# A change to a kernel

A Trainium2 kernel in raw Bass. Each change is traced through the code before it is run; then its result is given, and at the end why.

## The inputs

From the reference program:

~~~python
D_MODEL = 1024
BATCH = 1
SEQ = 128
DEPTH = 4
DEC_BATCH = 1
DEC_SEQ = 256
PAST_LEN = 128
GRID_W = 64
N_MIXERS = 3
N_ATTN_LAYERS = (DEPTH + 2) // 3
N_CONV_LAYERS = (DEPTH + 1) // 3
N_HGRN_LAYERS = DEPTH // 3
N_MOD = 9
N_NORMS = 6
D_FF = 2816
FFN_RES = 0.5
ATTN_HEADS = 16
ATTN_KV_HEADS = 4
ATTN_GROUPS = ATTN_HEADS // ATTN_KV_HEADS
HEAD_DIM = 64
ATTN_DIM = ATTN_HEADS * HEAD_DIM
WINDOW = 128
BLOCK = 128
ATTN_SCALE = HEAD_DIM ** -0.5
ROPE_BASE = 10000.0
ROPE_PAIRS_PER_AXIS = HEAD_DIM // 4
CONV_WIDTH = 3
HGRN_HEADS = 8
HGRN_DK = 128
HGRN_DV = D_MODEL // HGRN_HEADS
HGRN_FD = HGRN_HEADS * HGRN_DK
CHUNK = 16
EPS = 1e-6
kernel_name = 'hybrid_diffusion_prefix_trunk_step'
_drawn_inputs = setup_inputs
def setup_inputs(seed: int = 0) -> dict:
    key = jax.random.key(seed)
    ks = jax.random.split(key, 24)
    nrm = lambda k, shape, s: jax.random.normal(k, shape, jnp.float32) * s
    D = D_MODEL
    qkv_dim = ATTN_DIM + 2 * ATTN_KV_HEADS * HEAD_DIM
    return {
        'x_prompt': nrm(ks[0], (BATCH, SEQ, D), 1.0),
        'x_sample': nrm(ks[1], (DEC_BATCH, DEC_SEQ, D), 1.0),
        'cache_k': nrm(ks[2], (DEC_BATCH, N_ATTN_LAYERS, PAST_LEN, ATTN_KV_HEADS, HEAD_DIM), 1.0),
        'cache_v': nrm(ks[3], (DEC_BATCH, N_ATTN_LAYERS, PAST_LEN, ATTN_KV_HEADS, HEAD_DIM), 1.0),
        'state_hgrn': nrm(ks[4], (DEC_BATCH, N_HGRN_LAYERS, 2, HGRN_HEADS, HGRN_DK, HGRN_DV), 0.5),
        'c': nrm(ks[5], (DEC_BATCH, D), 1.0),
        'c_ctx': nrm(ks[6], (D,), 1.0),
        'w_ada': nrm(ks[7], (DEPTH, D, N_MOD * D), 0.5 * D ** -0.5),
        'b_ada': nrm(ks[8], (DEPTH, N_MOD * D), 0.01),
        'norm_g': 1.0 + nrm(ks[9], (DEPTH, N_NORMS, D), 0.05),
        'w_ffn_in': nrm(ks[10], (DEPTH, 2, D, 2 * D_FF), D ** -0.5),
        'w_ffn_out': nrm(ks[11], (DEPTH, 2, D_FF, D), D_FF ** -0.5),
        'w_attn_qkv': nrm(ks[12], (N_ATTN_LAYERS, D, qkv_dim), D ** -0.5),
        'w_attn_o': nrm(ks[13], (N_ATTN_LAYERS, ATTN_DIM, D), ATTN_DIM ** -0.5),
        'attn_sink': nrm(ks[14], (N_ATTN_LAYERS, ATTN_HEADS), 1.0),
        'w_conv_in': nrm(ks[15], (N_CONV_LAYERS, D, 3 * D), D ** -0.5),
        'conv_w': nrm(ks[16], (N_CONV_LAYERS, CONV_WIDTH, D), CONV_WIDTH ** -0.5),
        'conv_b': nrm(ks[17], (N_CONV_LAYERS, D), 0.01),
        'w_conv_out': nrm(ks[18], (N_CONV_LAYERS, D, D), D ** -0.5),
        'w_hgrn_in': nrm(ks[19], (N_HGRN_LAYERS, D, 3 * HGRN_FD + 2 * D), D ** -0.5),
        'hgrn_lb': nrm(ks[20], (2, DEPTH, HGRN_FD), 1.0),
        'hgrn_norm_g': 1.0 + nrm(ks[21], (N_HGRN_LAYERS, HGRN_DV), 0.05),
        'w_hgrn_out': nrm(ks[22], (N_HGRN_LAYERS, D, D), D ** -0.5),
    }
def setup_inputs(seed=0):
    import zlib
    import numpy as np
    out = dict(_drawn_inputs(seed))
    spreads = {}
    factors = {'state_hgrn': 8.0, 'attn_sink': 8.0, 'conv_b': 22.205, 'hgrn_norm_g': 17.066}
    for name, (base, spread) in spreads.items():
        noise = np.random.default_rng([zlib.crc32(name.encode()), seed]).standard_normal(out[name].shape)
        drawn = base * np.exp(spread * noise) if base else spread * noise
        out[name] = jnp.asarray(drawn.astype(out[name].dtype))
    for name, factor in factors.items():
        out[name] = (out[name] * factor).astype(out[name].dtype)
    return out
~~~

## The kernel

This version passes the check below. Parts that the changes do not touch are left out, as marked.

~~~python
from contextlib import ExitStack
import numpy as np
import concourse.bass as bass
from concourse import mybir
F32 = mybir.dt.float32
F32R = mybir.dt.float32r
I32 = mybir.dt.int32
ALU = mybir.AluOpType
ACT = mybir.ActivationFunctionType
AX_X = mybir.AxisListType.X
P = 128
D = 1024
DC = D // P
TP, TS = 128, 256
T = TP + TS
NT = T // P
# ... lines 17 to 29 left out
LEVELS = 7
CREDIT = 4
RAW, RING, H2 = 4, 6, 4
# ... lines 33 to 69 left out
    for lv in range(5):
# ... lines 71 to 81 left out
def build(nc, ins, outs, n_sub=12):
# ... lines 83 to 112 left out
    def hgrn_column(p):
        kind, head = hgrn_block(p)
        return HGRN_COLUMNS.index(kind) * D + head * P
    def mixer_blocks(s):
# ... lines 117 to 119 left out
        elif sub_kind[s] == "conv":
# ... lines 121 to 129 left out
    for s in range(N_SUB):
# ... lines 131 to 133 left out
        for ph in mine:
            ph.block0, ph.use0 = at, list(uses)
            at += 4 * ph.groups
            if ph.kind != "qkv":
                uses = [u + (ph.groups if ph.kind != "hgrn" else
                             sum(hgrn_bank(p) == j for p in range(4 * ph.groups))) for j, u in enumerate(uses)]
# ... lines 140 to 156 left out
        return {f + 1: u for f, u in sums_of(s).items()}
    def slabs_at(s, f):
        u0, u1 = units_of[s]
# ... lines 160 to 166 stand in the diff
                direct_units.append(u)
                continue
            for k in range(DC):
# ... lines 170 to 172 left out
    def ada_src(u, k):
        return W["w_ada"][u // N_MOD, k * P:(k + 1) * P, (u % N_MOD) * D:(u % N_MOD + 1) * D]
# ... lines 175 to 180 left out
    def place(name, shape, dt, offset=None):
        size = int(np.prod(shape[1:])) * 4
        size = (size + 31) // 32 * 32
        if offset is None:
# ... lines 185 to 200 left out
    h_hi = place("h_hi", [P, DC, T], F32R)
# ... lines 202 to 204 left out
    w_hi = place("w_hi", [P, RING, D], F32R)
    w_lo = place("w_lo", [P, RING, D], F32R)
# ... lines 207 to 246 left out
    psum = [psum_stack.enter_context(nc.psum_tensor(f"bank{n}", [P, 512], F32)) for n in range(8)]
# ... lines 248 to 251 left out
    w_hi_made, w_lo_made, block_done = sem("w_hi_made"), sem("w_lo_made"), sem("block_done")
# ... lines 253 to 255 left out
    ada_first_in = [sem(f"ada_first_in{n}") for n in range(2 * DC)]
    fold_made, sums_made = sem("fold_made"), sem("sums_made")
    ada_used, rows_copied, rows_made = sem("ada_used"), sem("rows_copied"), sem("rows_made")
    ada_turned, mods_made = sem("ada_turned"), sem("mods_made")
# ... lines 260 to 274 left out
    def need(eng, signal, n):
        if n > 0:
            eng.wait_ge(signal, n)
# ... lines 278 to 281 left out
    ada_first = [put(f"ada_first{n}", [P, D]) for n in range(2 * DC)]
# ... lines 283 to 335 left out
    LOW = 5
# ... lines 337 to 367 left out
    def evacuated(eng, s, p):
        bank = hgrn_bank(p)
        eng.wait_ge(bank_free[bank], phases[s][0].use0[bank] + hgrn_uses(p) + 2)
# ... lines 371 to 376 left out
    woven_made = per_slot("woven_made")
    k_init, v_turned, vt_copied = per_slot("k_init"), per_slot("v_turned"), per_slot("vt_copied")
    Q_STEPS, K_STEPS, T_STEPS, SCORE_STEPS = 2 + 2 * LEVELS + 2, 2 * LEVELS, LEVELS + 1, LEVELS + 1
    q_step, k_step, t_step, scr_done, merged = (
# ... lines 381 to 423 left out
    def pe_attn(pe, s, first_two, in_block, out_part, ada_half, ada_turn):
        mm = nc.tensor.matmul
        a, mi, b0 = attn_number(s), mixer_number(s), first_block[s]
# ... lines 427 to 453 left out
        def rotate(n):
# ... lines 455 to 462 left out
            mm(psum[rope_bank(n)][:, 0:TS], stat, qkv[:, src, TP:T], start=True, stop=True).then_inc(rope_rot, 1)
        def scores(j):
# ... lines 465 to 481 left out
            for x, half in enumerate(halves):
                mm(psum[2 * x][:, T:T + P], q[x][0], kd[half, g, 0:TP], start=True, stop=True).then_inc(score_done, 1)
# ... lines 484 to 518 left out
        def unit_half(u, half):
            def slab(n):
                pe.wait_ge(ada_first_in[half * (DC // 2) + n], 2 * 16)
# ... lines 522 to 524 left out
            else:
                pe.wait_ge(rows_copied, direct_units.index(u) + 1)
# ... lines 527 to 550 left out
        pe.wait_ge(mods_made, units_end[s])
# ... lines 552 to 580 left out
        a, mi, b0 = attn_number(s), mixer_number(s), first_block[s]
# ... lines 582 to 659 left out
        a, b0 = attn_number(s), first_block[s]
# ... lines 661 to 726 left out
    def gp_attn(gp, s):
        G = nc.gpsimd
        a, mi = attn_number(s), mixer_number(s)
        def cosine(n):
            kind, i = ROPE_ORDER[n]
            gp.wait_ge(rope_rot, ROPE * a + n + 1)
            if kind == "k":
                gp.wait_ge(k_dup_copied, KVH * a + i + 1)
            G.tensor_tensor(rope_dst(n), rope_dst(n), cos_t, ALU.mult).then_inc(rope_cos, 1)
        def low_part(c):
            gp.wait_ge(mix_hi_made, DC * mi + c + 1)
            G.tensor_tensor(o_lo[:, c, :], tmp[:, 2 + c % 2, :], o_hi[:, c, :].bitcast(F32),
                            ALU.subtract).then_inc(o_lo_made, 1)
        gp.wait_ge(attn_in, 16 * 5 * (a + 1))
# ... lines 741 to 786 left out
    def gp_mix(gp, ph, i):
        G = nc.gpsimd
        if ph.kind == "conv_g":
            for j in range(4):
                c = 4 * i + j
                gp.wait_ge(mix_hi_made, DC * mixer_number(ph.s) + c + 1)
# ... lines 793 to 810 left out
    def sp_hgrn_start(sp, s):
        sp.wait_ge(block_done, phases[s][0].block0 + 1)
        sp.dma_start(hg_mask[:, :, :].rearrange("p l q -> p (l q)"), ins["k_masks"]).then_inc(mask_in, 16)
        sp.wait_ge(mods_made, units_end[s])
# ... lines 815 to 832 left out
    def pe_hgrn(pe, s, first_two, in_block, out_part):
        mm = nc.tensor.matmul
        ph = phases[s][0]
        def diagonal(z, i):
# ... lines 837 to 839 left out
            for t in range(NT):
                for g in range(4):
                    rows = slice(t * P + 32 * g, t * P + 32 * g + 32)
                    for d in range(DIRS):
                        last = mm(psum[SCORE + z][32 * g:32 * g + 32, 32 * t:32 * t + 32], hg_kr[z][:, d, rows],
                                  hg_q[:, 2 * i + z, rows], start=(d == 0), stop=(d == 1), tile_position=(0, 32 * g))
            last.then_inc(scr_done[z], 1)
        def turn_v(z, i):
            evacuated(pe, s, SLOTS * i + 6 + z)
            need(pe, st_copied[z], i)
# ... lines 850 to 853 left out
        def level(z, i, lv):
            if lv < LOW:
                pe.wait_ge(woven_made[z], LOW * i + lv + 1)
            else:
                pe.wait_ge(k_step[z], K_STEPS * i + 2 * lv)
            pe.wait_ge(q_step[z], Q_STEPS * i + 2 + 2 * lv)
            if lv < LOW:
                b = 1 << lv
                if lv == 0:
                    pe.wait_ge(diag_copied[z], i + 1)
                need(pe, merged[z], LOW * i + lv)
                out = psum[SCORE + z][:, level_cols(lv)]
                for t in range(NT):
                    for g in range(4):
                        first = t * P + 32 * g
                        last = mm(out[32 * g:32 * g + 32, 32 * t:32 * t + 32], hg_m[z][:, first:first + 32],
                                  woven(hg_qp[z], first, 32, b), start=True, stop=True, tile_position=(0, 32 * g))
                last.then_inc(scr_done[z], 1)
                return
            b = 1 << lv
            need(pe, o_step[z], i)
            for t in range(NT):
                for n in range(P // b):
                    d = n % 2
                    m = n + 1 - 2 * d
                    last = mm(psum[OUT + z][n * b:(n + 1) * b, t * P + m * b:t * P + (m + 1) * b],
                              hg_kr[z][:, d, t * P + n * b:t * P + (n + 1) * b],
                              query(z, d)[:, t * P + m * b:t * P + (m + 1) * b],
                              start=True, stop=True, tile_position=(0, n * b))
            last.then_inc(scr_done[z], 1)
        def across(z, i):
            pe.wait_ge(k_step[z], K_STEPS * (i + 1))
            pe.wait_ge(q_step[z], Q_STEPS * i + 2 + 2 * LEVELS)
            pe.wait_ge(diag_copied[z], i + 1)
            pe.wait_ge(merged[z], LOW * (i + 1))
            for d in range(DIRS):
                mm(psum[SCORE + z][:, d * P:(d + 1) * P], hg_kr[z][:, d, (1 + d) * P:(2 + d) * P],
# ... lines 891 to 895 left out
        def end_state(z, i):
            pe.wait_ge(kt_copied[z], i + 1)
            vt = values_of(2 * i + z)
            for d in range(DIRS):
                last = mm(psum[BYTOKEN + z][:, d * P:(d + 1) * P], far_keys(2 * i + z)[:, d, :], vt[:, 0, :],
                          start=True, stop=True)
            last.then_inc(st_done[z], 1)
        def output(z, i):
# ... lines 904 to 908 left out
            mm(out[:, 0:P], vt[:, 0, :], sc[:, 0:P], start=True, stop=True)
            for d in range(DIRS):
                mm(out[:, P:T], hg_in[z][:, d, :], query(z, d)[:, P:T], start=(d == 0), stop=False,
                   skip_group_check=True)
            for t in range(1, NT):
                mm(out[:, t * P:(t + 1) * P], vt[:, t, :], sc[:, t * P:(t + 1) * P],
                   start=False, stop=False, skip_group_check=True)
                d = 2 - t
                last = mm(out[:, t * P:(t + 1) * P], vt[:, NT - t, :], x[:, d, :],
                          start=False, stop=True, skip_group_check=True)
            last.then_inc(o_done[z], 1)
        def norm_sums(z, i):
            pe.wait_ge(o_gated[z], i + 1)
            for t in range(NT):
                last = mm(psum[OUT + z][:, T + t:T + t + 1], hg_q[:, 2 * i + z, t * P:(t + 1) * P], ones[:, 0:1],
                          start=True, stop=True)
            last.then_inc(o_var[z], 1)
        def norm_spread(z, i):
            pe.wait_ge(o_dg_made[z], i + 1)
            mm(psum[OUT + z][:, 0:T], ones[:, :], hg_v[:, 2 * i + z, :], start=True, stop=True).then_inc(o_spread[z], 1)
        def step(i, k):
# ... lines 930 to 932 left out
            for z in range(2):
                if k < LEVELS:
                    level(z, i, k)
                elif k == LEVELS:
                    across(z, i)
                elif k == LEVELS + 1:
                    end_state(z, i)
            for z in range(2):
                if k == 0 and i > 0:
                    norm_sums(z, i - 1)
                elif k == 2 and i > 0:
                    norm_spread(z, i - 1)
                elif k == 3:
                    turn_v(z, i)
                elif k == LEVELS + 1:
                    output(z, i)
        for p in range(1, in_blocks[s]):
            if p == 1:
                first_two(s, (0, 1))
                pe.wait_ge(mods_made, units_end[s])
                continue
            bank = hgrn_bank(p)
            pe.wait_ge(bank_free[bank], ph.use0[bank] + hgrn_uses(p) + 1)
            in_block(ph.block0 + p, bank)
# ... lines 957 to 968 left out
        for c in range(DC - TAIL):
            out_part(c, (1, 2))
            for z in range(2):
                if c == 0:
                    norm_sums(z, last_pair)
                elif c == 1:
# ... lines 975 to 979 left out
    def act_hgrn(act, s, split):
# ... lines 981 to 983 left out
        act.wait_ge(mods_made, units_end[s])
        def evacuate(p):
            kind, h = hgrn_block(p)
            bank = hgrn_bank(p)
            act.wait_ge(block_done, ph.block0 + p + 1)
            if kind == "v":
                A(hg_v[:, h, :], psum[bank][:, 0:T], ACT.Copy).then_inc(bank_free[bank], 1)
            else:
                if p >= 2:
                    evacuated(act, s, p - 2)
                A(tmp[:, p % 2, :], psum[bank][:, 0:T], ACT.Sigmoid).then_inc(sig_made, 1)
        def keys(z, i):
            need(act, kr_turned[z], i)
# ... lines 997 to 1000 left out
        def weave(z, i, lv):
            if lv == 0:
# ... lines 1003 to 1008 stand in the diff
            act.wait_ge(scr_done[z], SCORE_STEPS * i + 1)
            need(act, s_copied[z], 5 * i)
# ... lines 1011 to 1015 left out
        def scores(z, i):
            sc = hg_q[:, 2 * i + z, :]
            act.wait_ge(scr_done[z], SCORE_STEPS * i + 1 + LEVELS)
            A(sc, psum[OUT + z][:, 0:T], ACT.Copy).then_inc(s_copied[z], 1)
            act.wait_ge(merged[z], LOW * (i + 1))
# ... lines 1021 to 1029 left out
        def end_state(z, i):
            act.wait_ge(st_done[z], i + 1)
            need(act, state_stored[z], 16 * i)
# ... lines 1033 to 1040 left out
        def step(i, k):
            for z in range(2):
                if k == 0:
                    diagonal(z, i)
                elif k == 3:
                    values(z, i)
                elif k == LEVELS - 1:
                    scores(z, i)
                elif k == LEVELS:
                    far(z, i)
                elif k == LEVELS + 1:
                    end_state(z, i)
                elif k == LEVELS + 2 and i + 1 < PAIRS:
                    keys(z, i + 1)
                    weave(z, i + 1, 0)
            for z in range(2):
                if k == LEVELS + 1 and i >= 0:
                    squares(z, i)
                elif k == 3 and i > 0:
                    high_part(z, i - 1)
        for p in range(in_blocks[s]):
# ... lines 1062 to 1066 left out
            split(ph.block0 + p + 6)
            i, k = slot_of(p)
            if i >= 0 and k < LOW - 1:
# ... lines 1070 to 1096 left out
    def dve_hgrn(dve, s, split):
# ... lines 1098 to 1100 left out
        def evacuate(p):
# ... lines 1102 to 1105 left out
            bank, sig, freed = psum[hgrn_bank(p)][:, 0:T], tmp[:, p % 2, :], bank_free[hgrn_bank(p)]
# ... lines 1107 to 1110 left out
            elif kind == "q":
                V.scalar_tensor_tensor(out=hg_q[:, h, :], in0=bank, scalar=P ** -0.5, in1=sig,
                                       op0=ALU.mult, op1=ALU.mult).then_inc(freed, 1)
            else:
                V.tensor_tensor(hg_g[:, h, :], bank, sig, ALU.mult).then_inc(freed, 1)
        def queries(z, i):
            need(dve, o_done[z], i)
# ... lines 1118 to 1121 left out
        def level(z, i, lv):
            h = 2 * i + z
            dve.wait_ge(scr_done[z], SCORE_STEPS * i + 2 + lv)
            dve.wait_ge(q_step[z], Q_STEPS * i + 2 + 2 * lv)
            if lv > 0:
                dve.wait_ge(t_step[z], T_STEPS * i + 1 + lv)
            for d in range(DIRS):
                part = halves(query(z, d), 1 << lv)[:, :, 1 - d]
                V.tensor_tensor(part, part, decay(z, d, h, lv, d), ALU.mult).then_inc(q_step[z], 1)
        def merge(z, i, lv):
            if lv == 0:
                dve.wait_ge(diag_copied[z], i + 1)
            need(dve, merged[z], LOW * i + lv)
# ... lines 1135 to 1137 left out
        def far(z, i):
            dve.wait_ge(kr_turned[z], i + 1)
            dve.wait_ge(t_step[z], T_STEPS * (i + 1))
# ... lines 1141 to 1166 left out
        def step(i, k):
# ... lines 1168 to 1170 left out
            for z in range(2):
                if k == 1 and i > 0:
                    norm_diagonal(z, i - 1)
                elif k == LEVELS:
                    far(z, i)
                elif k == LEVELS + 2 and i + 1 < PAIRS:
                    queries(z, i + 1)
            for z in range(2):
                if k < LEVELS:
                    level(z, i, k)
            for z in range(2):
                if k < LOW:
# ... lines 1183 to 1185 left out
                elif k == 2 and i > 0:
                    norm_output(z, i - 1)
        for p in range(in_blocks[s]):
# ... lines 1189 to 1197 left out
            split(ph.block0 + p + 6)
# ... lines 1199 to 1202 left out
            for z in range(2):
                make(z, last_pair)
    def gp_hgrn_core(gp, s):
# ... lines 1206 to 1218 stand in the diff
                                    ALU.mult).then_inc(t_step[z], 1)
            else:
                gp.wait_ge(t_step[z], T_STEPS * i + 1 + lv)
# ... lines 1222 to 1227 stand in the diff
        def norm_root(z, i):
            gp.wait_ge(var_read[z], i + 1)
            G.tensor_tensor(hg_r[z][:, 4:4 + NT], hg_r[z][:, 0:NT], m_half, ALU.pow).then_inc(root_made[z], 1)
        def low_part(z, i):
            h = 2 * i + z
            gp.wait_ge(mix_hi_made, DC * mi + h + 1)
            G.tensor_tensor(o_lo[:, h, :], tmp[:, 2 + z, :], o_hi[:, h, :].bitcast(F32),
                            ALU.subtract).then_inc(o_lo_made, 1)
        for i in range(PAIRS):
# ... lines 1237 to 1242 stand in the diff
                    elif lv == 3 and i > 0:
                        low_part(z, i - 1)
        for make in (norm_root, low_part):
# ... lines 1246 to 1263 left out
    def _(sp):
        def load_block(b):
            need(sp, w_lo_made, b - RAW + 1)
# ... lines 1267 to 1271 left out
        def load_ada(u, k):
# ... lines 1273 to 1276 left out
                sp.wait_ge(fold_made, 2 * (n - DC // 2 + 1))
            sp.dma_start(ada_raw[:, n % (DC // 2), :], ada_src(u, k)).then_inc(ada_landed[n % (DC // 2)], 16)
# ... lines 1279 to 1287 stand in the diff
            sp.dma_start(g_dram[s].rearrange("g c p -> p (g c)"), g_out[:, :, :].rearrange("p g c -> p (g c)"),
                         allow_slow_non_contiguous=True).then_inc(g_written, 16)
        def read_gains(s):
            sp.wait_ge(g_written, 16 * (s + 1))
            need(sp, og_made, 2 * NT * s)
            src = g_dram[s:s + 1].rearrange("s g c p -> s (g c p)").to_broadcast([P, 2 * D])
            sp.dma_start(g_rows[:, :, :].rearrange("p g d -> p (g d)"), src).then_inc(g_landed, 16)
        def sub_layer(s):
            b0 = first_block[s]
            slabs = {}
            if sub_kind[s] == "ffn":
                for f in range(FC):
                    for n, slab in enumerate(slabs_at(s, f)):
                        slabs.setdefault(at_a(f) + 3 + n, []).append(slab)
            for b in range(n_blocks(s)):
                if s > 0 or b >= 4:
                    load_block(b0 + b)
                for u, k in slabs.get(b, ()):
# ... lines 1306 to 1314 left out
                elif b == (3 if sub_kind[s] == "attn" else 12):
                    sp_core_start(sp, s)
                elif sub_kind[s] == "hgrn" and b % SLOTS == 4 and b > 2 * SLOTS:
# ... lines 1318 to 1326 left out
            if sub_kind[s] == "hgrn":
                for z in range(2):
                    sp.wait_ge(scr_done[z], SCORE_STEPS * (PAIRS - 1) + 1 + LOW)
            read_gains(s)
            if sub_kind[s] == "hgrn":
# ... lines 1332 to 1338 stand in the diff
                            (CB, 8, W["conv_b"].rearrange("l (r p) -> (l r) p", p=P)),
                            (CC, 8, W["c"].rearrange("b (r p) -> (b r) p", p=P)),
# ... lines 1341 to 1361 left out
    def _(pe):
        mm = nc.tensor.matmul
        def in_block(b, bank):
            pe.wait_ge(w_lo_made, b + 1)
            out = psum[bank][:, 0:T]
            for k in range(DC):
                wh = w_hi[:, b % RING, k * P:(k + 1) * P]
                wl = w_lo[:, b % RING, k * P:(k + 1) * P]
                mm(out, wh, h_hi[:, k, :], start=(k == 0), stop=False)
                mm(out, wh, h_lo[:, k, :], start=False, stop=False)
                last = mm(out, wl, h_hi[:, k, :], start=False, stop=(k == DC - 1))
            last.then_inc(block_done, 1)
        def first_blocks(s, banks):
            b0, n = first_block[s], 2 * NT * (s + 1)
            for pair in range(DC // 2):
                pe.wait_ge(h_low_made if pair < 2 else h_high_made, n - 1 + pair % 2)
                rest = slice(P, T)
                for j, bank in enumerate(banks):
                    if pair == 0:
                        pe.wait_ge(w_lo_made, b0 + j + 1)
                    for k in (2 * pair, 2 * pair + 1):
                        for w in (w_hi, w_lo):
                            mm(psum[bank][:, rest], w[:, (b0 + j) % RING, k * P:(k + 1) * P], h_hi[:, k, rest],
                               start=False, stop=False, skip_group_check=True)
            for half in (1, 0):
                pe.wait_ge(h_lo_made, (NT - 1) * (2 * (s + 1) - half))
                pe.wait_ge(h_lo_last, 2 * (s + 1) - half)
                for j, bank in enumerate(banks):
                    for k in range(4 * half, 4 * half + 4):
                        last = mm(psum[bank][:, 0:T], w_hi[:, (b0 + j) % RING, k * P:(k + 1) * P], h_lo[:, k, :],
                                  start=False, stop=(k == 3), skip_group_check=True)
                    if half == 0:
# ... lines 1394 to 1406 stand in the diff
            out = psum[2 * t + n][:, :]
            mm(out, hi[:, tokens(t)], w_hi[:, b % RING, columns(n)], start=opens, stop=False)
            mm(out, hi[:, tokens(t)], w_lo[:, b % RING, columns(n)], start=False, stop=False)
            return mm(out, lo[:, tokens(t)], w_hi[:, b % RING, columns(n)], start=False, stop=closes)
# ... lines 1411 to 1419 left out
        def out_block(s, c, b, tiles=range(NT)):
            pe.wait_ge(w_lo_made, b + 1)
# ... lines 1422 to 1435 left out
        def out_tail(s, chunks, b):
# ... lines 1437 to 1439 left out
            for t in range(NT):
                for n, i in late_last if t == 0 else order:
                    if t == 0 and n == 0:
                        pe.wait_ge(w_lo_made, b + i + 1)
# ... lines 1444 to 1448 left out
                    elif i == TAIL - 1:
# ... lines 1450 to 1452 left out
            if e < N_SUB:
                turn_normed(e, 1)
                if sub_kind[s] == "ffn":
                    pe.wait_ge(a_read, FC * (ffn_number(s) + 1))
                    pe.wait_ge(b_read, FC * (ffn_number(s) + 1))
                    need(pe, mods_made, units_end[s])
# ... lines 1459 to 1462 left out
        def ada_half(half, bank, slab):
            for n in range(DC // 2):
                k = (half % 2) * (DC // 2) + n
                for q in range(4):
                    last = mm(psum[bank][32 * q:32 * q + 32, 0:ADA_COLS], cond[:, k, :],
# ... lines 1468 to 1470 left out
        def fold_columns(u, bank):
            pe.wait_ge(sums_made, sum_number[u])
            need(pe, mods_made, u)
            parts = fold_sums[:, :, :].rearrange("p g (c r) -> p r c g", r=4)
            for r in range(4):
                out = psum[bank][32 * r:32 * r + 32, T:T + 2 * DC].rearrange("p (c g) -> p c g", g=2)
                last = mm(out, quad, parts[:, r], start=True, stop=True, tile_position=(0, 32 * r))
            last.then_inc(ada_turned, 1)
        def ada_turn(u, bank):
            pe.wait_ge(rows_made, direct_units.index(u) + 1)
            for c in range(2):
                out = psum[bank][:, 0:16].rearrange("p (q c g) -> p c q g", c=2, g=2)[:, c]
                last = mm(out, ada_rows[:, c * P:(c + 1) * P], sel, start=True, stop=True)
            last.then_inc(ada_turned, 1)
# ... lines 1485 to 1490 left out
        def ffn(s):
            b0, n0 = first_block[s], FC * ffn_number(s)
            folds = folds_of(s)
            for f in range(FC):
# ... lines 1495 to 1506 left out
                if f in folds and f < FC - 1:
                    pe.wait_ge(mods_made, folds[f] + 1)
            out_tail(s, range(FC - TAIL, FC), b0 + at_o(FC - TAIL))
        def mixer(s):
# ... lines 1511 to 1517 left out
            if sub_kind[s] == "attn":
                pe_attn(pe, s, first_blocks, in_block, out_part, ada_half, ada_turn)
# ... lines 1520 to 1523 left out
            for p in range(n_in):
                if p == 1:
                    first_blocks(s, (0, 1))
                elif p > 1:
# ... lines 1528 to 1534 left out
        def turn(n, source, rows):
            bank = n % 4
            if n >= 4:
                pe.wait_ge(turn_copied_v if n % 2 == 0 else turn_copied_a, (n - 4) // 2 + 1)
            nc.tensor.transpose(psum[bank][:, 0:rows], source, base_k[0:rows, 0:rows]).then_inc(turn_done, 1)
        pe.wait_ge(consts_in, 16)
        pe.wait_ge(vec_in, 16 * 11)
        for n, rows in enumerate(VEC_ROWS):
            turn(n, vin[0:rows, n, :], rows)
        pe.wait_ge(turn_copied_v, 3)
        pe.wait_ge(turn_copied_a, 3)
        pe.wait_ge(cond_made, 3)
        for half in range(4):
# ... lines 1548 to 1554 stand in the diff
                pe.wait_ge(rows_made, half // 2)
            def slab(n, half=half):
                pe.wait_ge(ada_first_in[4 * half + n], 16)
# ... lines 1558 to 1564 stand in the diff
        pe.wait_ge(mods_made, 2)
        first_tile(0)
        for s in range(N_SUB):
# ... lines 1568 to 1572 left out
    def _(act):
        A = nc.scalar.activation
        def split(b):
            if b >= len(blocks):
                return
            act.wait_ge(raw_landed[b % RAW], 16 * (b // RAW + 1))
            need(act, block_done, b - RING + 1)
            A(w_hi[:, b % RING, :], raw[:, b % RAW, :], ACT.Copy).then_inc(w_hi_made, 1)
# ... lines 1581 to 1587 stand in the diff
            split_to = 6
            for f in range(FC):
                for b in range(split_to, at_a(f) + 6):
                    split(b0 + b)
                split_to = max(split_to, at_a(f) + 6)
                act.wait_ge(block_done, b0 + at_a(f) + 1)
                need(act, b_read, n0 + f - 1)
                A(tmp[:, f % 2, :], psum[6][:, 0:T], ACT.Silu).then_inc(a_read, 1)
                split(b0 + split_to)
                split_to += 1
            for b in range(split_to, n_blocks(s) + 2):
                split(b0 + b)
        def mixer(s):
            b0, n_in = first_block[s], in_blocks[s]
            if sub_kind[s] == "attn":
                load_table(ACT.Exp)
                act_attn(act, s, split, ada_copy)
            for ph in phases[s]:
                if ph.kind == "hgrn":
                    act_hgrn(act, s, split)
                if ph.kind in ("hgrn", "qkv"):
                    continue
                for i in range(ph.groups):
                    for half in range(2):
                        act_mix(act, ph, i, half)
                        p = ph.block0 - b0 + 4 * i + 2 * half
                        split(b0 + p + 6)
                        split(b0 + p + 7)
            for c in range(6, DC - TAIL + 6):
                split(b0 + n_in + c)
# ... lines 1618 to 1627 left out
        def y_squares(e, t):
            for n in range(2):
# ... lines 1630 to 1634 left out
                need(act, squares_made, number - 2)
                A(junk[number % 3], y[:, t, columns(n)], ACT.Square, scale=1.0 / 32,
                  accum_out=y_ss[:, 2 * t + n:2 * t + n + 1]).then_inc(squares_made, 1)
# ... lines 1638 to 1643 stand in the diff
            for k in range(4 * half, 4 * half + 4):
                last = A(hf[:, t, k, :], psum[2 * t + half][:, k % 4 * P:(k % 4 + 1) * P], ACT.Identity,
                         bias=mod[:, 3 * e * DC + k, g:g + 1], scale=s_cols[:, k, g:g + 1])
# ... lines 1647 to 1649 left out
        def boundary(e):
# ... lines 1651 to 1656 left out
            elif e > 0:
# ... lines 1658 to 1668 left out
                y_squares(e, 2)
                modulate(e, 1, 1)
                modulate(e, 2, 1)
# ... lines 1672 to 1681 stand in the diff
                modulate(e, 2, 1)
                modulate(e, 2, 0)
            if e < N_SUB:
                for b in range(2, 6):
                    split(first_block[e] + b)
# ... lines 1687 to 1691 left out
        for n, (src, r0, nr) in enumerate(((bias_rows, 0, 128), (bias_rows, 128, 128), (bias_rows, 256, 32),
# ... lines 1693 to 1708 left out
    def _(dve):
        V = nc.vector
        def split(b):
            if b >= len(blocks):
                return
            dve.wait_ge(w_hi_made, b + 1)
            V.tensor_tensor(w_lo[:, b % RING, :], raw[:, b % RAW, :], w_hi[:, b % RING, :].bitcast(F32),
                            ALU.subtract).then_inc(w_lo_made, 1)
        def round_first(b):
            dve.wait_ge(raw_landed[b % RAW], 16 * (b // RAW + 1))
            V.tensor_copy(w_hi[:, b % RING, :], raw[:, b % RAW, :]).then_inc(w_hi_made, 1)
        def ada_add(half, bank):
            u = half // 2
            dve.wait_ge(ada_used, 2 * direct_units.index(u) + 2)
            dve.wait_ge(rows_copied, direct_units.index(u) + 1)
            V.tensor_tensor(ada_rows[:, :], psum[bank][:, 0:ADA_COLS], ada_rows[:, :], ALU.add).then_inc(rows_made, 1)
        def fold_slab(u, k):
            n = slab_number[u, k]
            dve.wait_ge(ada_landed[n % (DC // 2)], 16 * (n // (DC // 2) + 1))
            if k == 0:
                need(dve, sums_made, sum_number[u] - 1)
# ... lines 1730 to 1737 left out
        def fold_sum(u):
            dve.wait_ge(fold_made, fold_number[u, DC - 1])
            need(dve, ada_turned, u)
# ... lines 1741 to 1747 stand in the diff
        def ffn(s):
            b0, n0 = first_block[s], FC * ffn_number(s)
            sums, folds = sums_of(s), folds_of(s)
            split_to = 6
            for f in range(FC):
                if f > 0:
                    for b in range(split_to, at_a(f) + 7):
                        split(b0 + b)
# ... lines 1756 to 1758 left out
                need(dve, h2_lo_made, n0 + f - 1)
# ... lines 1760 to 1770 left out
            for b in range(split_to, n_blocks(s) + 2):
                split(b0 + b)
        def mixer(s):
            b0, n_in = first_block[s], in_blocks[s]
            for ph in phases[s]:
                if ph.kind == "hgrn":
                    dve_hgrn(dve, s, split)
                elif ph.kind == "qkv":
                    dve_attn(dve, s, split, ada_add, mod_add)
                if ph.kind in ("hgrn", "qkv"):
                    continue
                for i in range(ph.groups):
                    for half in range(2):
                        dve_mix(dve, ph, i, half)
                        p = ph.block0 - b0 + 4 * i + 2 * half
                        split(b0 + p + 6)
                        split(b0 + p + 7)
            for c in range(6, DC - TAIL + 6):
                split(b0 + n_in + c)
# ... lines 1790 to 1811 left out
        def normed(e, t):
            dve.wait_ge(y_r_made, NT * e + t + 1)
            need(dve, y_made, 2 * (NT * (e - 1) + t) + 2 if e > 0 else 0)
            need(dve, hn_turned, 2 * (NT * e + t) - 2)
# ... lines 1816 to 1818 left out
        def hi_of(e, t, half):
            dve.wait_ge(hf_high if half else hf_low, NT * e + t + 1)
            ks = slice(4 * half, 4 * half + 4)
            V.tensor_copy(h_hi[:, ks, tokens(t)], hf[:, t, ks, :]).then_inc(h_high_made if half else h_low_made, 2)
        def hi_last(e, half):
# ... lines 1824 to 1829 stand in the diff
                last = V.tensor_scalar(h_hi[:, k, tokens(t)], psum[2 * t + half][:, k % 4 * P:(k % 4 + 1) * P],
                                       s_cols[:, k, g:g + 1], mod[:, 3 * e * DC + k, g:g + 1], ALU.mult, ALU.add)
                if k % 2 == 1:
                    last.then_inc(h_high_made if half else h_low_made, 1)
        def lo_last(e, half):
# ... lines 1835 to 1837 left out
            V.tensor_tensor(h_lo[:, ks, tokens(t)], hf[:, t, ks, :], h_hi[:, ks, tokens(t)].bitcast(F32),
                            ALU.subtract).then_inc(h_lo_last, 1)
        def boundary(e):
            if e == 0:
                for t in range(NT):
# ... lines 1843 to 1857 stand in the diff
                lo_last(e, 0)
            elif e < N_SUB:
# ... lines 1860 to 1869 left out
                hi_of(e, 0, 0)
# ... lines 1871 to 1873 left out
                hi_of(e, 0, 1)
# ... lines 1875 to 1877 left out
                hi_of(e, 1, 0)
                y_variance(e, 2)
                normed(e, 2)
                hi_of(e, 1, 1)
# ... lines 1882 to 1891 left out
            if e < N_SUB:
                for b in range(2, 6):
                    split(first_block[e] + b)
# ... lines 1895 to 1913 left out
    @blk.gpsimd
    def _(gp):
# ... lines 1916 to 1922 stand in the diff
            n = cols_n[0] = cols_n[0] + 1
            G.tensor_tensor(s_cols[:, :, :], mod[:, mod_cols(3 * s + 1), :], g, ALU.mult).then_inc(cols_step, 1)
            gp.wait_ge(cols_step, n)
            G.tensor_tensor(s_cols[:, :, :], s_cols[:, :, :], g, ALU.add).then_inc(s_ready, 1)
        def out_gains(s):
            gp.wait_ge(mods_made, 3 * s + 3)
            need(gp, g_written, 16 * s)
# ... lines 1930 to 1936 left out
            gp.wait_ge(cols_step, n)
# ... lines 1938 to 1942 left out
        def out_root(e, t):
            gp.wait_ge(o_var_made, NT * (e - 1) + t + 1)
            G.tensor_tensor(o_r[:, t:t + 1], o_var_t[:, t:t + 1], m_half[:, 0:1], ALU.pow).then_inc(o_r_made, 1)
        def y_root(e, t):
            gp.wait_ge(y_var_made, NT * e + t + 1)
            G.tensor_tensor(y_r[:, t:t + 1], y_var_t[:, t:t + 1], m_half[:, 0:1], ALU.pow).then_inc(y_r_made, 1)
        def lo_half(e, t, half):
            gp.wait_ge(h_high_made if half else h_low_made, 2 * (NT * e + t) + 2)
            ks = slice(4 * half, 4 * half + 4)
            G.tensor_tensor(h_lo[:, ks, tokens(t)], hf[:, t, ks, :], h_hi[:, ks, tokens(t)].bitcast(F32),
                            ALU.subtract).then_inc(h_lo_made, 1)
        def boundary(e):
# ... lines 1955 to 1961 left out
            elif e < N_SUB:
# ... lines 1963 to 1965 left out
                gp.wait_ge(h_high_made, 2 * (NT * e + NT - 2) + 2)
# ... lines 1967 to 1972 left out
        def ffn(s):
            n0 = FC * ffn_number(s)
            for f in range(FC):
                if f == FC - TAIL:
                    gains(s)
                gp.wait_ge(h2_hi_made, n0 + f + 1)
                G.tensor_tensor(h2_lo[:, f % H2, :], tmp[:, 2 + f % 2, :], h2_hi[:, f % H2, :].bitcast(F32),
                                ALU.subtract).then_inc(h2_lo_made, 1)
        def mixer(s):
            for ph in phases[s]:
                if ph.kind == "conv_g":
                    gains(s)
                for i in range(ph.groups):
                    gp_mix(gp, ph, i)
            if sub_kind[s] == "hgrn":
                gains(s)
            elif sub_kind[s] == "attn":
                out_gains(s)
            gp_core(gp, s)
            if sub_kind[s] == "attn":
                scale_gains(s + 1)
        gp.sem_inc(o_lo_made, CREDIT)
        gp.wait_ge(turn_copied_a, 2)
        gp.wait_ge(turn_copied_v, 3)
        gp.wait_ge(consts_set, 2)
# ... lines 1998 to 2024 left out
~~~

## The check

Each version is built for the chip and then run in the instruction-level simulator with its race detector on. The run must end, and the outputs must be finite and agree with the reference within bounds. A version can fail by a data race, a semaphore race, a deadlock, NaN or inf, wrong values, a read of memory that it has not written, or a refusal by the build. The simulator fills memory that was never written with NaN and refuses most reads of bytes that still belong to an earlier tile. The race detector takes semaphore waits and drains, with what follows from them, as order. Queue order serves between TensorE's matmuls and transposes, except in the row-tile case below; on another engine it does not order a compute instruction's write after an earlier compute instruction's read, whatever the distance. It also counts as data races, when nothing orders them, two engines on one PSUM bank and 32-partition quadrant, reads included; two matmuls from different row tiles of one tiling mode into one bank and quadrant; and two Pool instructions in which different Q7 cores both read or both write the same 16 partitions, the cores being counted from each operand's start partition. A wait on an engine's compute instruction covers its earlier compute instructions. Most reads of SBUF or PSUM bytes last written under another tensor's name are refused, padding included.

## Change 1, to the kernel above

~~~diff
--- before.py
+++ after.py
@@ -160,7 +160,9 @@
         u = u0 + f // FOLD_F
         return [(u, 2 * (f % FOLD_F) + n) for n in range(2)] if u < u1 else []
     slab_number, fold_number, sum_number = {}, {}, {}
-    direct_units = [0, 1]
+    direct_units = [1, 0]
+    def turned_ahead(u):
+        return direct_units.index(u) if u < 2 else u
     for s in range(N_SUB):
         for u in range(*units_of[s]):
             if sub_kind[s] != "ffn":
@@ -1003,6 +1005,7 @@
                 act.wait_ge(k_init[z], 2 * i + 2)
                 need(act, scr_done[z], SCORE_STEPS * (i - 1) + 1 + LOW if i > 0 else 0)
             else:
+                act.wait_ge(scr_done[z], SCORE_STEPS * i + 1 + lv)
                 act.wait_ge(k_step[z], K_STEPS * i + 2 * lv)
             A(hg_m[z][:, :], woven(hg_kr[z], 0, T, 1 << lv), ACT.Copy).then_inc(woven_made[z], 1)
         def diagonal(z, i):
@@ -1206,13 +1209,11 @@
         G = nc.gpsimd
         mi = mixer_number(s)
         gp.wait_ge(mods_made, units_end[s])
-        def level(z, i, lv):
+        def decays(z, i, lv):
             h = 2 * i + z
             if lv == 0:
                 need(gp, q_step[z], Q_STEPS * i)
-            gp.wait_ge(scr_done[z], SCORE_STEPS * i + 2 + lv)
-            need(gp, k_step[z], K_STEPS * i + 2 * lv)
-            if lv == 0:
+                gp.wait_ge(scr_done[z], SCORE_STEPS * i + 1)
                 for d in range(DIRS):
                     f = hg_f[d][:, h, :].rearrange("p (n two) -> p n two", two=2)
                     G.tensor_tensor(hg_t[z][:, d, 0:DECAYS[1]], f[:, :, 0], f[:, :, 1],
@@ -1222,6 +1223,16 @@
                 t = hg_t[z][:, :, DECAYS[lv - 1]:DECAYS[lv]].rearrange("p d (n two) -> p d n two", two=2)
                 G.tensor_tensor(hg_t[z][:, :, DECAYS[lv]:DECAYS[lv + 1]], t[:, :, :, 0], t[:, :, :, 1],
                                 ALU.mult).then_inc(t_step[z], 1)
+        def level(z, i, lv):
+            h = 2 * i + z
+            if lv < LOW:
+                gp.wait_ge(scr_done[z], SCORE_STEPS * i + 1)
+                gp.wait_ge(woven_made[z], LOW * i + lv + 1)
+            else:
+                gp.wait_ge(scr_done[z], SCORE_STEPS * i + 2 + lv)
+            need(gp, k_step[z], K_STEPS * i + 2 * lv)
+            if lv > 0:
+                gp.wait_ge(t_step[z], T_STEPS * i + 1 + lv)
             for d in range(DIRS):
                 part = halves(hg_kr[z][:, d, :], 1 << lv)[:, :, d]
                 G.tensor_tensor(part, part, decay(z, d, h, lv, 1 - d), ALU.mult).then_inc(k_step[z], 1)
@@ -1237,6 +1248,8 @@
             for lv in range(LEVELS):
                 for z in range(2):
                     level(z, i, lv)
+                for z in range(2):
+                    decays(z, i, lv)
                 for z in range(2):
                     if lv == 0 and i > 0:
                         norm_root(z, i - 1)
@@ -1279,9 +1292,9 @@
         def load_unit(s, u, b):
             if b == 6:
                 sp.wait_ge(block_done, first_block[s])
-            elif b == 12:
+            elif b == 8:
                 sp.wait_ge(ada_used, 2 * direct_units.index(u) + 1)
-            for k in {3: (0, 1, 2), 6: (3, 4, 5), 12: (6, 7)}.get(b, ()):
+            for k in {3: (0, 1, 2), 6: (3, 4, 5), 8: (6, 7)}.get(b, ()):
                 sp.dma_start(unit_slab[k][:, :], ada_src(u, k)).then_inc(ada_first_in[k], 16)
         def write_gains(s):
             sp.wait_ge(g_ready, s + 1)
@@ -1332,7 +1345,7 @@
                 sp_core(sp, s)
         def first_slabs(ns):
             for n in ns:
-                sp.dma_start(ada_first[n][:, :], ada_src(n // DC, n % DC)).then_inc(ada_first_in[n], 16)
+                sp.dma_start(ada_first[n][:, :], ada_src(direct_units[n // DC], n % DC)).then_inc(ada_first_in[n], 16)
         first_slabs(range(3))
         sp.dma_start(base_k[:, :], ins["k_base"]).then_inc(consts_in, 16)
         for r0, nr, src in ((CW, 24, W["conv_w"].rearrange("l j (r p) -> (l j r) p", p=P)),
@@ -1394,13 +1407,15 @@
                         last.then_inc(block_done, 1)
         def first_tile(s):
             b0 = first_block[s]
-            for k in range(DC):
+            places = [(k, j) for k in range(DC) for j in range(2)]
+            if s == 0:
+                places = [(k, j) for j in range(2) for k in range(DC)]
+            for k, j in places:
                 pe.wait_ge(h_low_made if k < 4 else h_high_made, 2 * NT * s + 2)
-                for j, bank in enumerate(first_banks(s)):
-                    pe.wait_ge(w_lo_made, b0 + j + 1)
-                    for w in (w_hi, w_lo):
-                        mm(psum[bank][:, 0:P], w[:, (b0 + j) % RING, k * P:(k + 1) * P], h_hi[:, k, 0:P],
-                           start=(k == 0 and w is w_hi), stop=False, skip_group_check=True)
+                pe.wait_ge(w_lo_made, b0 + j + 1)
+                for w in (w_hi, w_lo):
+                    mm(psum[first_banks(s)[j]][:, 0:P], w[:, (b0 + j) % RING, k * P:(k + 1) * P], h_hi[:, k, 0:P],
+                       start=(k == 0 and w is w_hi), stop=False, skip_group_check=True)
         def first_banks(s):
             return (6, 7) if sub_kind[s] == "ffn" else (0, 1)
         def out_half(b, t, n, hi, lo, opens, closes):
@@ -1548,7 +1563,7 @@
             if half == 2:
                 for t in range(NT):
                     turn_normed(0, t)
-                ada_turn(0, 7)
+                ada_turn(1, 7)
             if half % 2 == 1:
                 pe.wait_ge(rows_copied, half // 2 + 1)
             elif half > 0:
@@ -1558,7 +1573,7 @@
                 return ada_first[4 * half + n]
             ada_half(half, 6, slab)
         pe.wait_ge(mods_made, 1)
-        ada_turn(1, 7)
+        ada_turn(0, 7)
         pe.wait_ge(consts_set, 1)
         for _ in range(UNREAD):
             mm(psum[6][:, 0:P], ident, ones[:, :], start=True, stop=True)
@@ -1581,7 +1596,7 @@
         def ada_copy(half, bank):
             u = half // 2
             act.wait_ge(ada_used, 2 * direct_units.index(u) + 1)
-            need(act, ada_turned, u)
+            need(act, ada_turned, turned_ahead(u))
             A(ada_rows[:, :], psum[bank][:, 0:ADA_COLS], ACT.Copy).then_inc(rows_copied, 1)
         def ffn(s):
             b0, n0 = first_block[s], FC * ffn_number(s)
@@ -1638,6 +1653,7 @@
         def modulate(e, t, half):
             act.wait_ge(hn_turned, 2 * (NT * e + t) + half + 1)
             act.wait_ge(s_ready, e + 1)
+            act.wait_ge(mods_made, 3 * e + 2)
             if t == NT - 1 and half == 0:
                 act.wait_ge(h_low_made, 2 * NT * (e + 1))
             g = group_of(t)
@@ -1672,10 +1688,10 @@
                 modulate(e, 2, 0)
             else:
                 y_squares(e, 0)
-                ada_copy(0, 6)
+                ada_copy(2, 6)
                 y_squares(e, 1)
                 y_squares(e, 2)
-                ada_copy(2, 6)
+                ada_copy(0, 6)
                 for t in range(NT - 1):
                     modulate(e, t, 0)
                     modulate(e, t, 1)
@@ -1741,7 +1757,7 @@
             V.tensor_reduce(fold_sums[:, :, :], fold[:, :, :].rearrange("p g (b i) -> p g b i", i=32), AX_X, ALU.add,
                             apply_transpose=True).then_inc(sums_made, 1)
         def mod_add(u, bank, at=0):
-            dve.wait_ge(ada_turned, u + 1)
+            dve.wait_ge(ada_turned, turned_ahead(u) + 1)
             bias = b_cols[:, mod_cols(u)].unsqueeze(2).to_broadcast([P, DC, 2])
             V.tensor_tensor(mod[:, mod_cols(u), :], psum[bank][:, at:at + 2 * DC].rearrange("p (c g) -> p c g", g=2),
                             bias, ALU.add).then_inc(mods_made, 1)
@@ -1824,6 +1840,7 @@
             t, g = NT - 1, group_of(NT - 1)
             dve.wait_ge(hn_turned, 2 * (NT * e + t) + half + 1)
             dve.wait_ge(s_ready, e + 1)
+            dve.wait_ge(mods_made, 3 * e + 2)
             if half == 1:
                 dve.wait_ge(hf_high, NT * e + t + 1)
             for k in range(4 * half, 4 * half + 4):
@@ -1843,15 +1860,17 @@
                     y_variance(e, t)
                 for t in range(NT):
                     normed(e, t)
-                for u in range(2):
+                for u in (1, 0):
                     ada_add(2 * u + 1, 6)
                     mod_add(u, 7)
-                for b in range(2):
-                    round_first(b)
-                    split(b)
-                for t in range(NT - 1):
-                    hi_of(e, t, 0)
-                    hi_of(e, t, 1)
+                round_first(0)
+                split(0)
+                hi_of(e, 0, 0)
+                round_first(1)
+                hi_of(e, 0, 1)
+                split(1)
+                hi_of(e, 1, 0)
+                hi_of(e, 1, 1)
                 hi_last(e, 0)
                 hi_last(e, 1)
                 lo_last(e, 1)
@@ -1916,7 +1935,7 @@
         G = nc.gpsimd
         cols_n = [0]
         def scale_gains(s):
-            gp.wait_ge(mods_made, 3 * s + 2)
+            gp.wait_ge(mods_made, 3 * s + 2 if s > 0 else 1)
             for signal, n in ((h_low_made, 2 * NT * s), (h_high_made, 2 * NT * s), (hf_low, NT * s), (hf_high, NT * s)):
                 need(gp, signal, n)
             g = g_cols[:, norm_col(s, 0):norm_col(s, 0) + DC].unsqueeze(2).to_broadcast([P, DC, 2])
~~~

### Trace

1. Hunks in order:
- `direct_units = [1, 0]`, plus `turned_ahead(u)`: order of the first two modulation units.
- ACT `weave`: a `scr_done` wait for lv > 0 before writing `hg_m[z]`.
- GpSimd `level` is split into `decays` (`hg_t`, `t_step`) and `level` (`hg_kr`, `k_step`), with new waits on `woven_made` and `scr_done`.
- The GpSimd loop calls both `level`s, then both `decays`.
- `load_unit`: slabs 6 and 7 move from b == 12 to b == 8.
- `first_slabs`: source unit is `direct_units[n // DC]`.
- `first_tile`: for s == 0 the bank loop is outermost.
- Prologue `ada_turn` order 1, 0; ACT `ada_copy` order 2, 0; DVE `ada_add`/`mod_add` order 1, 0.
- `modulate` and `hi_last` wait `mods_made` ≥ 3e + 2; `scale_gains(0)` waits only 1.
- DVE boundary 0: `round_first`, `split` and `hi_of` interleaved.

2. Prologue counts. Slabs 0–7 now hold unit 1 and 8–15 unit 0. PE half 0 and half 1 read slabs 0–7, and `k = (half % 2) * 4 + n` matches the source index `n % DC`. ACT `ada_copy(2, 6)` has u = 1, index 0: it waits `ada_used` ≥ 1 and `need(ada_turned, 0)`, giving `rows_copied` = 1. PE half 1 waits `rows_copied` ≥ 1. DVE `ada_add(3, 6)` waits `ada_used` ≥ 2 and `rows_copied` ≥ 1, giving `rows_made` = 1. At half 2 `ada_turn(1, 7)` waits `rows_made` ≥ 0 + 1, giving `ada_turned` = 1. `mod_add(1, 7)` waits 0 + 1, giving `mods_made` = 1.

Then `ada_copy(0, 6)` waits `ada_used` ≥ 3 and `ada_turned` ≥ 1, so `ada_rows` is overwritten only after the turn read it. Half 3 waits `rows_copied` ≥ 2; `ada_add(1, 6)` waits 4 and 2; `ada_turn(0, 7)` follows `mods_made` ≥ 1, so bank 7 has been read, and waits `rows_made` ≥ 2. `mod_add(0, 7)` waits `ada_turned` ≥ 2. All counts agree.

3. Could the prologue wait in a circle? ACT's second copy needs `ada_turn(1, 7)`, which PE issues after `turn_normed(0, t)`. Those need DVE `normed`, which needs the y squares; ACT issues all three `y_squares` before `ada_copy(0, 6)`. DVE issues `normed` before `ada_add(3, 6)`. No cycle.

4. Later units: `turned_ahead(u)` is u for u ≥ 2, and appended units keep index 2 onward. After two turns and two adds the totals are 2 as before, so `fold_sum`'s `need(dve, ada_turned, u)` and `need(pe, mods_made, u)` hold.

5. `scale_gains(0)` waits `mods_made` ≥ 1 and reads `mod_cols(1)`. The first increment is now unit 1, so that data exists. Does it lose cover for `g_cols`? `mods_made` = 1 follows PE's `ada_turn`, which follows PE's `turn_copied_v` ≥ 3 and `turn_copied_a` ≥ 3. DVE writes unit 0's columns meanwhile, which are disjoint.

6. The shift read moves out of that cover: `modulate` reads `mod[:, 3 * e * DC + k, ...]`, unit 0 at e = 0. `act.wait_ge(mods_made, 3 * e + 2)` asks for 2, met only after `mod_add(0)`; `hi_last` has the same wait on DVE, behind its own two adds. At e > 0 the value 3e + 2 was already demanded by `scale_gains(e)` before `s_ready`, so no new blocking arises.

7. DVE boundary 0. `w_hi_made` is incremented by DVE (`round_first`) and ACT (`split`). Could ACT `split(2)` raise it before `round_first(1)`, now placed later? ACT first runs `modulate(e, 2, 0)`, which waits `h_low_made` ≥ 6. That is 2 + 2 from `hi_of(0, 0)`, `hi_of(1, 0)` and 2 from `hi_last(0, 0)`, all after `round_first(1)` on DVE. The count stays unambiguous. `split(0)` waits 1 and `split(1)` waits 2, both from earlier DVE instructions. `hi_of(0, 0)` waits `hf_low` ≥ 1 from ACT, which needs `s_ready` and `mods_made` 2; neither depends on the later rounds.

8. `first_tile(0)`: bank 6 takes k = 0..7, then bank 7. Each bank has its own `start=(k == 0 and w is w_hi)`. The Trainium skill's PSUM page says `first_mm` clears the bits of that bank only, so `first_blocks` still overwrites columns P:T first and adds afterwards. j = 0 waits `w_lo_made` ≥ 1 and `h_high_made` ≥ 2, j = 1 waits 2; DVE reaches all these without PE's `first_tile`. Bank 6's UNREAD matmuls follow `rows_made` ≥ 2 and bank 7's reader is covered by `mods_made` ≥ 2. For s > 0 the list is k outer, j inner, the old order.

9. HGRN `level`, lv < 5. Who reads `hg_kr` before GpSimd changes it? The diagonal matmuls, covered by `scr_done` ≥ 8i + 1, and ACT `weave`, covered by `woven_made` ≥ 5i + lv + 1. PE level lv < LOW reads `hg_m` and `hg_qp`, so the old wait for its matmul is unnecessary for `hg_kr`. From lv = 5 PE reads `hg_kr` and the old wait 8i + 2 + lv is kept.

10. Does running ahead let ACT overwrite `hg_m`? `weave(lv)` needs PE level lv − 1 finished: diagonal 1 plus lv levels, so 8i + 1 + lv, exactly the added wait. For lv = 0 the old lines wait 8(i − 1) + 6, the end of level 4. Formerly the same order came through `k_step`, so no new dependency or cycle enters here.

11. `decays`: lv = 0 gives two `t_step` increments, each later level one, total 8 = `T_STEPS`. `level(lv)` for lv > 0 waits 8i + 1 + lv; after `decays(lv − 1)` the count is 8i + 2 + (lv − 1), equal. Level 0 uses no `hg_t`.

Could `decays(0)` of pair i overwrite `hg_t` still read for pair i − 1? DVE's reads end with `far`, covered by `q_step` ≥ 18i. GpSimd's own are covered by `k_step` ≥ 14i in the preceding `level(z, i, 0)`. `hg_f` is behind the diagonal, whose keys come from `k_init`.

12. New GpSimd order against DVE and PE. At lv = 6, `level` needs PE level 6, which needs `q_step` 18i + 14, DVE level 5, which needs `t_step` 8i + 6, the result of `decays(4)`, issued earlier. At lv = 5 PE needs DVE level 4 and `decays(3)`. `norm_root` still runs in lv = 0 after work that needs only the diagonal and weave. No cycle.

13. `load_unit` at b == 8. SP now waits there for the unit's first half, so PE must issue that half with blocks up to 8 loaded. Slabs 0–2 come at b = 3 and 3–5 at b = 6, so half 0 can have all of slabs 0–3 before b = 8. The place of `unit_half(u, 0)` among PE's blocks is in left-out lines; if it stood behind block 9 the wait would close a cycle. The overlay of slabs 6 and 7 is left out too, but the `ada_used` wait guarding them is retained.

14. Weighing: the printed waits close every moved access. The riskiest new access is GpSimd's earlier rewrite of `hg_kr`, closed by `gp.wait_ge(woven_made[z], LOW * i + lv + 1)` with the diagonal wait; its partner on `hg_m` is closed by the wait in `weave`. The remaining doubt is a deadlock through SP at b == 8, which no printed line shows. The forecast is a pass.

Verdict before the run: it passes the check (chance of passing: 82 in 100).

### Result

The version passed the check. It also gave the right result on a Trainium2 chip.

## Why change 1 passed

A near version read memory that it had not written, or went out of bounds:

~~~text
RuntimeError: Attempt to read data for sbuf tensor mod_70 (id: 27) accessed memory that's uninitialized
~~~

From that version to this one:

~~~diff
--- before.py
+++ after.py
@@ -1293,7 +1293,7 @@
             if b == 6:
                 sp.wait_ge(block_done, first_block[s])
-            elif b == 9:
+            elif b == 8:
                 sp.wait_ge(ada_used, 2 * direct_units.index(u) + 1)
-            for k in {3: (0, 1, 2), 6: (3, 4, 5), 9: (6, 7)}.get(b, ()):
+            for k in {3: (0, 1, 2), 6: (3, 4, 5), 8: (6, 7)}.get(b, ()):
                 sp.dma_start(unit_slab[k][:, :], ada_src(u, k)).then_inc(ada_first_in[k], 16)
         def write_gains(s):
@@ -1654,4 +1654,5 @@
             act.wait_ge(hn_turned, 2 * (NT * e + t) + half + 1)
             act.wait_ge(s_ready, e + 1)
+            act.wait_ge(mods_made, 3 * e + 2)
             if t == NT - 1 and half == 0:
                 act.wait_ge(h_low_made, 2 * NT * (e + 1))
@@ -1840,4 +1841,5 @@
             dve.wait_ge(hn_turned, 2 * (NT * e + t) + half + 1)
             dve.wait_ge(s_ready, e + 1)
+            dve.wait_ge(mods_made, 3 * e + 2)
             if half == 1:
                 dve.wait_ge(hf_high, NT * e + t + 1)
~~~

The riskiest point is the read of unit 0's shift columns. `direct_units = [1, 0]` makes unit 1 the first to be added into `mod`, and `scale_gains(0)` now waits only for `mods_made` 1, so `s_ready` no longer implies that unit 0 is written. Before the change that same wait asked for `3 * s + 2`, which is 2, and covered both units.

`modulate` at e = 0 reads `bias=mod[:, 3 * e * DC + k, g:g + 1]`, unit 0's columns. The line that keeps it right is `act.wait_ge(mods_made, 3 * e + 2)`, met only after `mod_add(0, 7)`.

The near version lacks that line and its twin in `hi_last`, and its message reports an uninitialized read of `mod_70`. The reader is not named. It is likely ACT's `modulate`: `hi_last` stands behind both `mod_add` calls on the DVE queue, while ACT's waits on `hn_turned` and `s_ready` leave `mod_add(0, 7)` uncovered. The `hi_last` wait makes DVE's own order explicit: the Trainium skill's VectorE page says that the drain between instructions does not make a same-engine read-after-write safe, though it found one intervening instruction enough, and `round_first`, `split` and `hi_of` stand between here. The other difference, b == 9 against 8, touches the slab loads and not this read.

The rule, no read of memory not yet written, comes from the check and the message; the missing order comes from the code.

The trace in hindsight. Step 6 decided it: it saw the shift read leave `s_ready`'s cover and closed it with the new `mods_made` wait of 2. Step 7 is false where it says the increments from `hi_of(0, 0)`, `hi_of(1, 0)` and `hi_last(0, 0)` come "all after `round_first(1)`": `hi_of(e, 0, 0)` is issued before `round_first(1)`. The target of 6 is still 2 + 2 + 2 with the last four behind `round_first(1)`, so its conclusion stands. Step 13 rested on left-out lines for the place of `unit_half`; the pass settles its deadlock doubt in the simulator, and the reported chip result agrees. Step 11 took DVE's reads of `hg_t`, and where they end, from lines partly left out.

To carry over. When the order in which producers raise a shared counter is swapped and one consumer's wait is lowered, check every reader that relied on that consumer's signal for the other producer's data, and give it its own wait.
